# A change to a kernel

A Trainium2 kernel in raw Bass. Each change is traced through the code before it is run; then its result is given, and at the end why.

## The inputs

From the reference program:

~~~python
D_MODEL = 2048
BATCH = 1
SEQ = 256
DEPTH = 2
N_A = DEPTH // 2
N_B = DEPTH - N_A
A_QK_DIM = 128
A_V_DIM = 2 * A_QK_DIM
A_HEADS = D_MODEL // A_V_DIM
A_WIDTH = A_HEADS * A_V_DIM
B_HEAD_DIM = 128
B_HEADS = D_MODEL // B_HEAD_DIM
B_WIDTH = B_HEADS * B_HEAD_DIM
BLOCK = 128
NEG = -1e30
EPS = 1e-5
DN_ALPHA = (2.0 * DEPTH) ** 0.25
DN_BETA = (8.0 * DEPTH) ** -0.25
DEPTH_2 = 1
GRID_W = 64
CTX_LEN = 256
N_MIXERS = 2
S5_GROUP = 16
S5_GROUPS = D_MODEL // S5_GROUP
S5_STATE = 64
S5_DT_MIN = 0.001
S5_DT_MAX = 0.1
HG_HEADS = 16
HG_DK = D_MODEL // HG_HEADS
HG_DV = D_MODEL // HG_HEADS
HG_CHUNK = 32
MLP_HIDDEN = 4 * D_MODEL
NORM_EPS = 1e-6
_drawn_inputs = setup_inputs
def setup_inputs(seed=0):
    out = dict(first_inputs(seed))
    for name, value in second_inputs(seed + 1).items():
        if name != "x":
            out[name + "_2"] = value
    return out
def setup_inputs(seed=0):
    import zlib
    import numpy as np
    out = dict(_drawn_inputs(seed))
    spreads = {}
    factors = {'b_mod': 5.731,
     'a_lam_q1': 7.892,
     'a_lam_k1': 8.0,
     'a_lam_q2': 8.0,
     'a_lam_k2': 6.597,
     'a_subln_g': 25.873,
     'kv_b_mod': 8.0,
     'ctx_2': 83.456,
     'c_ctx_2': 158.848,
     'norm_mix_pre_2': 3.799,
     'norm_mix_post_2': 4.011,
     'norm_mlp_pre_2': 3.584,
     'norm_mlp_post_2': 4.133,
     's5_a_re_2': 200.0,
     's5_a_im_2': 3.732,
     's5_log_dt_2': 4.764,
     's5_b_re_2': 4.348,
     's5_b_im_2': 4.294,
     's5_c_re_2': 4.315,
     's5_c_im_2': 4.269}
    for name, (base, spread) in spreads.items():
        noise = np.random.default_rng([zlib.crc32(name.encode()), seed]).standard_normal(out[name].shape)
        drawn = base * np.exp(spread * noise) if base else spread * noise
        out[name] = __import__('jax').numpy.asarray(drawn.astype(out[name].dtype))
    for name, factor in factors.items():
        out[name] = (out[name] * factor).astype(out[name].dtype)
    return out
~~~

## The kernel

This version passes the check below. Parts that the changes do not touch are left out, as marked.

~~~python
import math
from contextlib import ExitStack
import concourse.bass as bass
from concourse import mybir
F32 = mybir.dt.float32
ALU = mybir.AluOpType
ACT = mybir.ActivationFunctionType
AX = mybir.AxisListType.X
MUL, ADD, SUB, MAX, MIN = ALU.mult, ALU.add, ALU.subtract, ALU.max, ALU.min
D = 2048
KT = 16
ALPHA = 4.0 ** 0.25
LAM_INIT = 0.8 - 0.6 * math.exp(-0.3 * 0)
QK_SCALE = 128.0 ** -0.5
GELU_C = math.sqrt(2.0 / math.pi)
NSLOT = 3
SLOTF = 4096
DOUBLINGS = 10
class Queue:
    def __init__(self, sem):
        self.sem, self.n, self.items, self.seen = sem, 0, [], {}
    def wait(self, *tokens):
        for tok in tokens:
            if tok is None:
                continue
            if not isinstance(tok[-1], int):
                self.wait(*tok)
                continue
            sem, val = tok
            if self.seen.get(id(sem), 0) < val:
                self.seen[id(sem)] = val
                self.items.append(lambda e, s=sem, v=val: e.wait_ge(s, v))
    def do(self, fn, *tokens, inc=True):
        self.wait(*tokens)
        if inc:
            self.n += 1
            self.items.append(lambda e, f=fn: f(e).then_inc(self.sem, 1))
        else:
            self.items.append(fn)
        return (self.sem, self.n)
    @property
    def t(self):
        return (self.sem, self.n)
    def run(self, e):
        for f in self.items:
            f(e)
def pipeline(n, stages):
    for t in range(n + len(stages) - 1):
        for s in range(len(stages) - 1, -1, -1):
            if 0 <= t - s < n:
                stages[s](t - s)
def build(nc, A, out):
    with ExitStack() as ctx:
        sem = lambda name: ctx.enter_context(nc.semaphore(name))
        P, V, S, G = (Queue(sem(n)) for n in ("s_pe", "s_dve", "s_act", "s_pool"))
        SP = Queue(sem("s_sp"))
        dma_count = {}
        def dma(q, dst, src, s, *tokens):
            q.wait(*tokens)
            dma_count[s] = dma_count.get(s, 0) + 16
            q.items.append(lambda e: e.dma_start(dst, src).then_inc(sems[s], 16))
            return (sems[s], dma_count[s])
        sems = {n: sem("d_" + n) for n in (
            ["rows", "x", "ctx", "lam", "sub", "b", "c", "ar", "ai", "dt", "hc", "ms", "cl0", "cl1", "kk", "out", "bc0", "bc1", "zf", "qkv", "sd"]
            + ["ringx"] + [f"st{i}" for i in range(4)] + ["at0", "at1", "at3", "p0", "p1", "p2", "p3", "x1"]
            + [f"ring{i}" for i in range(NSLOT)])}
        sb = lambda name, n: ctx.enter_context(nc.sbuf_tensor(name, [128, n], F32))
        ring = sb("ring", NSLOT * SLOTF)
        AR = sb("arena", 28672)
        LT = sb("LT", 2 * 128 * 17)
        L1, L2 = LT[:, 0:2304], LT[:, 2304:4352]
        MSB = sb("MSB", 2048)
        BBD = sb("BBD", 512)
        sm = sb("sm", 16 * 128)
        ident = sb("ident", 128)
        cols = sb("cols", 512)
        MODC = sb("MODC", 416)
        SF = sb("SF", 256 * 2)
        LR8 = sb("LR8", 256)
        LS8 = sb("LS8", 256)
        st = sb("st", 256)
        ACC = sb("ACC", 512)
        SUBG = sb("SUBG", 256)
        banks = [ctx.enter_context(nc.psum_tensor(f"bank{i}", [128, 512], F32)) for i in range(8)]
        m_state_d = nc.dram_tensor("m_state", [128, 128 * 256], F32).ap()
        cl_d = nc.dram_tensor("cl_out", [128, 128 * 256], F32).ap()
        proj_d = [nc.dram_tensor(f"proj{i}", [128, 4096], F32).ap() for i in range(4)]
        toep_d = nc.dram_tensor("toep", [8, 16, 128, 128], F32).ap()
        def reg(off, n):
            return AR[:, off:off + n]
        slots = [{"ap": ring[:, i * SLOTF:(i + 1) * SLOTF], "sem": f"ring{i}", "free": None} for i in range(NSLOT)]
        turn_of = {"n": 0}
        def next_slot():
            sl = slots[turn_of["n"] % len(slots)]
            turn_of["n"] += 1
            return sl
        def add_slot(ap, *tokens):
            k = turn_of["n"] % len(slots)
            slots[:] = slots[k:] + slots[:k]
            slots.insert(0, {"ap": ap, "sem": "ringx", "free": tokens})
            turn_of["n"] = 0
        def drop_slot():
            k = turn_of["n"] % len(slots)
            slots[:] = slots[k:] + slots[:k]
            turn_of["n"] = 0
            x_ = next(sl for sl in slots if sl["sem"] == "ringx")
            slots.remove(x_)
            return x_["free"]
        def load(src):
            sl = next_slot()
            n = 1
            for d_ in src.shape[1:]:
                n *= d_
            tv = sl["ap"][:, 0:n]
            if len(src.shape) == 3:
                tv = tv.rearrange("p (a b) -> p a b", a=src.shape[1])
            return sl, tv, dma(SP, tv, src, sl["sem"], sl["free"])
        def load_w(W, k0, n0, n=256):
            return load(W[k0:k0 + 2048, n0:n0 + n].rearrange("(k p) n -> p k n", p=128))
        def take(fn):
            return fn()
        def release(i, tok):
            i["free"] = tok
        bank_free = [None] * 8
        turn = {}
        def bank(group):
            k = turn.get(group, 0)
            turn[group] = k + 1
            i = group[k % len(group)]
            return i, banks[i], bank_free[i]
        GA = (0, 1, 2)
        GB = (3, 4)
        GC = (5, 6)
        def mm(o, l, r, start, stop, *w, inc=False):
            return P.do(lambda e: e.matmul(o, l, r, start=start, stop=stop, skip_group_check=True), *w, inc=inc)
        def tr(o, i, *w, inc=False, k=128):
            idn = ident[0:k, 0:k]
            return P.do(lambda e: e.transpose(o, i, idn), *w, inc=inc)
        def tt(q, o, a, b, op, *w):
            return q.do(lambda e: e.tensor_tensor(o, a, b, op), *w)
        def ts(q, o, a, s1, s2, o1, o2, *w):
            if s2 is None:
                return q.do(lambda e: e.tensor_scalar(o, a, s1, None, o1), *w)
            return q.do(lambda e: e.tensor_scalar(o, a, s1, s2, o1, o2), *w)
        def stt(o, a, s, b, o1, o2, *w):
            return V.do(lambda e: e.scalar_tensor_tensor(out=o, in0=a, scalar=s, in1=b, op0=o1, op1=o2), *w)
        def act(o, i, f, *w, **kw):
            return S.do(lambda e: e.activation(o, i, f, **kw), *w)
        def recip(o, a, *w):
            return V.do(lambda e: e.reciprocal(o, a), *w)
        def copy(q, o, a, *w):
            if q is S:
                return S.do(lambda e: e.copy(o, a), *w)
            return q.do(lambda e: e.tensor_copy(o, a), *w)
        def rsqrt(o, v, tmp, *w):
            a = act(tmp, v, ACT.Ln, *w)
            b = act(o, tmp, ACT.Exp, a, scale=-0.5)
            tt(V, tmp, o, o, MUL, b)
            tt(V, tmp, tmp, v, MUL, V.t)
            ts(V, tmp, tmp, -0.5, 1.5, MUL, ADD, V.t)
            return tt(V, o, o, tmp, MUL, V.t)
# ... lines 162 to 164 left out
        vecs = [("c", A["c"].rearrange("a (r n) -> (a r) n", n=128), 16),
# ... lines 166 to 171 left out
                ("npost", A["norm_mix_post_2"].rearrange("l (r n) -> (l r) n", n=128), 16),
                ("mpre", A["norm_mlp_pre_2"].rearrange("l (r n) -> (l r) n", n=128), 16),
                ("mpost", A["norm_mlp_post_2"].rearrange("l (r n) -> (l r) n", n=128), 16)]
        col = {}
        pos = 0
        rows_base = 0
        for name, src, n in vecs:
            col[name] = pos
            r = 0
            while r < n:
                tile, p0 = (pos + r) // 128, (pos + r) % 128
                m = min(n - r, 128 - p0)
                rows_tok = dma(SP, reg(rows_base + tile * 128, 128)[p0:p0 + m, :], src[r:r + m, :], "rows")
                r += m
            pos += n
# ... lines 187 to 195 left out
        for tile in range((ncol + 127) // 128):
            m = min(128, ncol - tile * 128)
            i, b, fr = bank(GA)
            t = tr(b[:, 0:m], reg(rows_base + tile * 128, 128)[0:m, :], rows_tok, id_tok, fr, inc=True, k=m)
            bank_free[i] = copy(V, cols[:, tile * 128:tile * 128 + m], b[:, 0:m], t)
        rows_read = P.t
        def C(name, a=0, n=16):
            return cols[:, col[name] + a:col[name] + a + n]
        cact = sm[:, 15 * 128:15 * 128 + 48]
        tmp = sm[:, 15 * 128 + 48:15 * 128 + 96]
        ts(V, tmp, C("c", 0, 48), -80.0, None, MAX, None, V.t)
        t = act(tmp, tmp, ACT.Exp, V.t, scale=-1.0)
        ts(V, tmp, tmp, 1.0, None, ADD, None, t)
        recip(tmp, tmp, V.t)
        cact_tok = tt(V, cact, tmp, C("c", 0, 48), MUL, V.t)
        cpair = cact[:, 16:48].rearrange("p (v k) -> p k v", v=2)
        MB0 = banks[7]
        m_off = {"m2": 0, "m2x": 96, "m0": 128, "kv": 176, "m1": 208}
        mod_tok = {}
        ones = sm[:, 14 * 128:14 * 128 + 1]
        ones_tok = V.do(lambda e: e.memset(ones, 1.0))
        acc_free = [None, None]
        wm, wm2 = A["w_mod"], A["w_mod_2"][0]
        groups = [("m0s", wm[0], "m0", 0, 32, "bm", 0), ("m2a", wm2, "m2", 0, 32, "bm2", 0),
                  ("m0g", wm[0], "m0", 32, 48, "bm", 0), ("m1s", wm[1], "m1", 0, 32, "bm", 48),
                  ("kv", A["kv_w_mod"], "kv", 0, 32, "bkv", 0), ("m1g", wm[1], "m1", 32, 48, "bm", 48), ("m2b", wm2, "m2", 32, 80, "bm2", 0),
                  ("m2c", wm2, "m2", 80, 96, "bm2", 0)]
        jobs = [(g, nt) for g in groups for nt in range(g[3], g[4], 2)]
        def mod(n=1, dve=False):
            for _ in range(n):
                mod_sums()
                if not jobs:
                    return
                (name, W, dst, nt0, nt1, bias, boff), nt = jobs.pop(0)
                base = m_off[dst]
                c0 = 0 if dst in ("m0", "m1") or dst == "kv" else 16
                i, w, tok = take(lambda: load_w(W, 0, 128 * nt))
                if name != "m2a" and dve:
                    h = mod.turn % 2
                    mod.turn += 1
                    a = mod.room[h]
                    ends = [None] * len(a)
                    for k in range(KT):
                        c_ = k % len(a)
                        if k < len(a):
                            ends[c_] = ts(V, a[c_], w[:, k, :], cact[:, c0 + k:c0 + k + 1], None, MUL, None, tok,
                                          acc_free[h], cact_tok)
                        else:
                            ends[c_] = stt(a[c_], w[:, k, :], cact[:, c0 + k:c0 + k + 1], a[c_], MUL, ADD, ends[c_])
                    release(i, V.t)
                    mod.pending.append((h, a, base + nt, V.t))
                else:
                    for j in range(2):
                        for k in range(KT):
                            if name == "m2a":
                                o, r = MB0[:, 256 + 2 * (nt + j):258 + 2 * (nt + j)], cpair[:, k, :]
                            else:
                                o, r = MB0[:, base + nt + j:base + nt + j + 1], cact[:, c0 + k:c0 + k + 1]
                            t = mm(o, w[:, k, j * 128:(j + 1) * 128], r, k == 0, k == KT - 1, tok, cact_tok,
                                   inc=(j == 1 and k == KT - 1))
                    release(i, t)
                if nt + 2 == nt1:
                    mod_sums()
                    if name == "m2a":
                        pr = MB0[:, 256:320].rearrange("p (n v) -> p v n", v=2)
                        tt(V, MODC[:, 0:32], pr[:, 0, :], C(bias, 0, 32), ADD, P.t)
                        tt(V, MODC[:, 96:128], pr[:, 1, :], C(bias, 0, 32), ADD)
                    else:
                        tt(V, MODC[:, base + nt0:base + nt1], MB0[:, base + nt0:base + nt1],
                           C(bias, boff + nt0, nt1 - nt0), ADD, P.t)
                    mod_tok[name] = V.t
                    P.wait(V.t)
        mod.turn = 0
        mod.pending = []
        mod.room = [[reg(4096 + 512 * h, 256), reg(4096 + 512 * h + 256, 256)] for h in range(2)]
        def mod_sums():
            for h, a, o, at in mod.pending:
                for j in range(2):
                    for n, x_ in enumerate(a):
                        acc_free[h] = mm(MB0[:, o + j:o + j + 1], x_[:, 128 * j:128 * j + 128], ones, n == 0,
                                         n == len(a) - 1, at, ones_tok, inc=(n == len(a) - 1))
            mod.pending = []
        def mod_until(name, **kw):
            while name not in mod_tok:
                mod(1, **kw)
        def M(name, a, n=16):
            return MODC[:, m_off[name] + a:m_off[name] + a + n]
        def bcast(dst, colap, *w):
            toks = []
            for q in range(4):
                i, b, fr = bank(GC)
                for j in range(4):
                    k = 4 * q + j
                    t = mm(b[:, 128 * j:128 * j + 128], colap[:, k:k + 1].to_broadcast([128, 128]), ident[:, :],
                           True, True, fr, *w, inc=(j == 3))
                bank_free[i] = copy(S, dst[:, 512 * q:512 * q + 512], b[:, :], t, *w)
            return bank_free[i]
        def x_transposed(src, dst, acol_, bcol_, *w):
            for k2 in range(8):
                i, b, fr = bank(GA)
                for j in range(2):
                    for t2 in range(2):
                        k = 2 * k2 + j
                        t = tr(b[:, 256 * j + 128 * t2:256 * j + 128 * t2 + 128], src[:, t2, 128 * k:128 * k + 128],
                               fr, *w, inc=(j == 1 and t2 == 1))
                for j in range(2):
                    k = 2 * k2 + j
                    if k2 % 2 == 0:
                        tok = ts(V, dst[:, k, :], b[:, 256 * j:256 * j + 256], acol_[:, k:k + 1], bcol_[:, k:k + 1],
                                 MUL, ADD, t, *w)
                    else:
                        tok2 = act(dst[:, k, :], b[:, 256 * j:256 * j + 256], ACT.Identity, t, *w,
                                   scale=acol_[:, k:k + 1], bias=bcol_[:, k:k + 1])
                bank_free[i] = V.t if k2 % 2 == 0 else S.t
            return tok, tok2
        R1, R2, R3, R4, R5 = 0, 4096, 8192, 12288, 16384
        def rms_stat(xv, junk, slot, eps, *w):
            for t2 in range(2):
                a = act(junk, xv[:, t2, :], ACT.Square, *w, S.t, accum_out=st[:, slot + 2 + t2:slot + 3 + t2])
            ts(V, st[:, slot + 2:slot + 4], st[:, slot + 2:slot + 4], 1.0 / D, eps, MUL, ADD, S.t)
            return rsqrt(st[:, slot:slot + 2], st[:, slot + 2:slot + 4], st[:, slot + 4:slot + 6], V.t)
        def make_u(xv, hv, rslot, abc, bbc, hc, hc2, U, step, *w):
            pe, pm, arrived = [None, None], [None, None], {}
            def rows(pc):
                cs = slice(256 * pc, 256 * pc + 256)
                hb = hc[:, 2048 * (pc % 2):2048 * (pc % 2) + 2048].rearrange("p (q n) -> p q n", q=8)
                for t2 in range(2):
                    stt(hv[:, t2, cs], xv[:, t2, cs], st[:, rslot + t2:rslot + t2 + 1], abc[:, cs], MUL, MUL, *w)
                for t2 in range(2):
                    tt(V, hv[:, t2, cs], hv[:, t2, cs], bbc[:, cs], ADD, V.t)
                for t2 in range(2):
                    arrived[pc] = dma(S, hb[16 * t2:16 * t2 + 16, :, :], hv[:, t2, cs], f"at{pc % 2}", V.t, pm[pc % 2])
# ... lines 328 to 348 left out
            return S.t
        def by_pair(dst, src, s_, q_, *w):
            n = dst.shape[1] // 2
            for d_ in range(2):
                for g2 in range(2):
                    tok = dma(q_, dst[64 * d_:64 * d_ + 64, n * g2:n * g2 + n], src[d_, 64 * g2:64 * g2 + 64], s_, *w)
            return tok
        hT = reg(24576, 4096).rearrange("p (k n) -> p k n", k=16)
# ... lines 357 to 360 left out
        for r_, nm in enumerate(("re", "im")):
# ... lines 362 to 366 left out
        mod.room = [[ACC[:, 0:256]], [ACC[:, 256:512]]]
# ... lines 368 to 378 left out
        gx = ACC
        def project(pnl):
            which, loc = pnl // 8, pnl % 8
            sbi = stage["n"] % len(stage["bufs"])
# ... lines 383 to 418 left out
        GXB = MSB[:, 1536:2048]
# ... lines 420 to 475 left out
        bank_free[i] = copy(V, sm[:, 0:512], b[:, :], t)
# ... lines 477 to 504 left out
        def to_state(raw_fn, dst, tok, *w):
            for r_ in range(2):
                for h4 in range(4):
                    i, b, fr = bank(GA)
                    for j in range(4):
                        for g2 in range(2):
                            t = mm(b[64 * g2:64 * g2 + 64, 128 * j:128 * j + 128], raw_fn(r_, g2, 4 * h4 + j),
                                   ident[:, :], True, True, tok, fr, inc=(j == 3 and g2 == 1))
                    bank_free[i] = copy(S, dst[:, r_, :, 4 * h4:4 * h4 + 4].rearrange("p d h -> p h d"),
                                        b[:, :].rearrange("p (h d) -> p h d", h=4), t, *w)
            return bank_free[i]
# ... lines 516 to 521 left out
        def bcw(x):
            return x.unsqueeze(2).to_broadcast([128, 128, 16])
# ... lines 524 to 530 left out
        def cmul(xr, xi, Lv, T, d0, outr, outi, t1, t2, neg, w_r, w_i):
            o4 = lambda y: y.rearrange("p (d t h) -> p d t h", d=8, t=T)
            for k in range(0, 8, 8):
                X = lambda x: x[:, d0:d0 + 8, :].unsqueeze(2).to_broadcast([128, 8, T, 16])
# ... lines 535 to 560 left out
        KK = reg(R1, 3840).rearrange("p (a j h) -> p a j h", a=16, j=15)
# ... lines 562 to 628 left out
        for t2 in range(2):
# ... lines 630 to 659 left out
        U = reg(R4, 4096).rearrange("p (g c) -> p g c", c=32)
# ... lines 661 to 669 left out
        rt = rms_stat(ctxv, hc[:, 0:2048], 0, 1e-6, ctx_tok, slot_read)
# ... lines 671 to 682 left out
        GXB = reg(R1 + 2048, 512)
        S.wait(stage["after"])
        pend["bl_free"] = (P.t, V.t, S.t, G.t)
        pend["ms"] = old_stage
        def bl_make(ch):
            return cmul(Bb[:, 0], Bb[:, 1], L2v, 8, 8 * ch, blr, bli, bt1, bt2, False,
                        (pend["bl_free"],), (pend["bl_free"],))[1]
# ... lines 690 to 703 left out
        def bl_v(ch):
            pend["v_pe"], pend["v_tok"] = v_matmuls(vmat, U, 8 * ch, Vc[:, :, :, 8 * ch:8 * ch + 8],
                                                    pend["ms_ready"], u_tok)
# ... lines 707 to 722 left out
        def chunk_step(cur, nxt, vk, *w, q=V):
            tt(q, t_1, cur, LR8[:, :], MUL, q.t, *w)
            tt(q, l_swap(t_2), l_swap(cur)[:, ::-1, :], l_swap(LS8[:, :]), MUL)
            tt(q, t_1, t_1, vk, ADD, q.t)
            return tt(q, nxt, t_1, t_2, ADD, q.t)
        scan = {"cur": stA, "nxt": stB, "k": 0}
        def scan_ctx(n):
            for k in range(scan["k"], min(scan["k"] + n, 32)):
                chunk_step(scan["cur"], scan["nxt"], Vc[:, k].rearrange("p r d -> p (r d)"), v_ctx)
                scan["cur"], scan["nxt"], scan["k"] = scan["nxt"], scan["cur"], k + 1
        V.do(lambda e: e.memset(stA, 0.0))
        xv = reg(0, 4096).rearrange("p (t n) -> p t n", t=2)
# ... lines 735 to 740 left out
        bcA, bcB = reg(12288, 2048), reg(14336, 2048)
        phase0 = (V.t, P.t, S.t, cl_all, ms_all)
        q_tok = dma(SP, reg(8192, 4096), proj_d[0], "p0", phase0, proj_tok[0])
# ... lines 744 to 746 left out
        g_tok = dma(SP, reg(0, 4096), proj_d[3], "p3", stage_read, proj_tok[3])
        V.wait(phase0)
        S.wait(phase0)
        def plus1(dst, a, *w):
            return ts(V, dst, a, 1.0, None, ADD, None, *w)
        def dense_T(hin, W, n0, npan, dst_fn, *w, side=None):
            for pnl in range(npan):
                i, wt, tok = take(lambda: load_w(W, 0, n0 + 256 * pnl))
                bi, b, fr = bank(GA)
                P.wait(fr, *w)
                for j in range(2):
                    for k in range(KT):
                        t = mm(b[:, 256 * j:256 * j + 256], wt[:, k, 128 * j:128 * j + 128], hin[:, k, :],
                               k == 0, k == KT - 1, tok, inc=(j == 1 and k == KT - 1))
                release(i, t)
                bank_free[bi] = dst_fn(pnl, b[:, :].rearrange("p (j n) -> p j n", j=2), t)
                if side:
                    side()
        def dense_N(hin, W, n0, npan, dst_fn, *w, kslots=1, side=None):
            for pnl in range(npan):
                bb = [bank(GB), bank(GC)] if kslots > 1 else [bank(GB), bank(GB)]
                for ks in range(kslots):
                    i, wt, tok = take(lambda: load_w(W, 2048 * ks, n0 + 256 * pnl))
                    for t2 in range(2):
                        bi, b, fr = bb[t2]
                        for k in range(KT):
                            t = mm(b[:, 0:256], hin[:, ks * KT + k, 128 * t2:128 * t2 + 128], wt[:, k, :],
                                   ks == 0 and k == 0, ks == kslots - 1 and k == KT - 1, tok, fr, *w,
                                   inc=(k == KT - 1))
                        if ks == kslots - 1:
                            bank_free[bi] = dst_fn(pnl, t2, b[:, 0:256], t)
                    release(i, t)
                if side:
                    side()
        def silu_panel(dst, ps, tk, ex, extra=None):
            t = act(ex, ps, ACT.Sigmoid, tk, V.t)
            if extra is not None:
                tt(V, ex, ex, extra, MUL, t)
                t = V.t
            return tt(V, dst, ps, ex, MUL, t)
        def put_q(pnl, b, t):
            return S.do(lambda e: e.mul(qT[:, 2 * pnl:2 * pnl + 2, :], b, QK_SCALE), t)
        def put_k(pnl, b, t):
            return copy(V, kT[:, 2 * pnl:2 * pnl + 2, :], b, t)
        def put_v(pnl, t2, b, t):
            return copy(S, vN[:, t2, 256 * pnl:256 * pnl + 256], b, t)
        exb = MSB[:, 0:256]
        h_dead = P.t
        NBUF = 3
# ... lines 796 to 800 left out
        def items_a(i):
            return i // 2, i % 2
        def a_scores(i):
            h, t2 = items_a(i)
            w_ = 128 * (t2 + 1)
            bi, b, fr = bank(GA)
            for c in range(2):
                t = mm(b[:, 256 * c:256 * c + w_], qT[:, 2 * h + c, 128 * t2:128 * t2 + 128],
                       kT[:, 2 * h + c, 0:w_], True, True, fr, q_tok, k_tok, inc=(c == 1))
            info[i] = {"b": bi, "s": t}
# ... lines 811 to 828 left out
        def a_mix(i):
            h, t2 = items_a(i)
            w_ = 128 * (t2 + 1)
            n = info[i]
            p = wk[:, i % NBUF, :].rearrange("p (c s) -> p c s", c=2)[:, :, 0:w_]
            sb_ = stat[:, 6 * (i % NBUF):6 * (i % NBUF) + 6]
            recip(sb_[:, 4:6], sb_[:, 2:4], n["e"])
            tt(V, sb_[:, 5:6], sb_[:, 5:6], nlam, MUL, V.t)
            ts(V, p[:, 0, :], p[:, 0, :], sb_[:, 4:5], None, MUL, None, V.t)
            n["a"] = stt(p[:, 0, :], p[:, 1, :], sb_[:, 5:6], p[:, 0, :], MUL, ADD, V.t)
        def a_turn(i):
            h, t2 = items_a(i)
            n = info[i]
            p = wk[:, i % NBUF, 0:256]
            bi, b, fr = bank(GB)
            for s in range(t2 + 1):
                t = tr(b[:, 128 * s:128 * s + 128], p[:, 128 * s:128 * s + 128], n["a"], fr, inc=(s == t2))
            n["tr"] = t
            w_ = 128 * (t2 + 1)
            bank_free[bi] = copy(V, aT_[:, i % NBUF * 2:i % NBUF * 2 + 2, :].rearrange("p a b -> p (a b)")[:, 0:w_],
                                 b[:, 0:w_], t, info.get(i - NBUF, {}).get("pv"))
            n["aT"] = bank_free[bi]
# ... lines 851 to 871 left out
        x_tok = dma(G, xv, A["x"][0].rearrange("(t p) n -> p t n", p=128), "x1", V.t)
        def to_T(src, dst, *w):
            for k2 in range(8):
                i, b, fr = bank(GA)
                for j in range(2):
                    for t2 in range(2):
                        k = 2 * k2 + j
                        t = tr(b[:, 256 * j + 128 * t2:256 * j + 128 * t2 + 128], src[:, t2, 128 * k:128 * k + 128],
                               fr, *w, inc=(j == 1 and t2 == 1))
                q_ = V if k2 % 2 else S
                bank_free[i] = copy(q_, dst[:, 2 * k2:2 * k2 + 2, :], b[:, :].rearrange("p (j n) -> p j n", j=2),
                                    t, *w)
            return V.t, S.t
        oT = qT
        toks = to_T(oN, oT, V.t, P.t)
        dmod = lambda: mod(1, dve=True)
        def residual(toks, W, gdone, side=None):
            def put(pnl, t2, b, t):
                cs = slice(256 * pnl, 256 * pnl + 256)
                tmp_ = MSB[:, 256 * t2:256 * t2 + 256]
                r = tt(V, tmp_, b, bcA[:, cs], MUL, t, gdone, V.t)
                stt(xv[:, t2, cs], xv[:, t2, cs], ALPHA, tmp_, MUL, ADD, V.t)
                return r
            dense_N(oT, W, 0, 8, put, *toks, side=side)
            return V.t
        def layer_norm(l, *w):
# ... lines 898 to 907 left out
            for t2 in range(2):
                for hf in range(2):
                    cs = slice(1024 * hf, 1024 * hf + 1024)
                    ts(V, xv[:, t2, cs], xv[:, t2, cs], mv[:, t2, 0:1], st[:, 6 + t2:7 + t2], SUB, MUL, V.t)
                    tt(V, xv[:, t2, cs], xv[:, t2, cs], bcA[:, cs], MUL, V.t, lg)
                    tt(V, xv[:, t2, cs], xv[:, t2, cs], bcB[:, cs], ADD, V.t, lb)
            return V.t
        mod_until("m0g", dve=True)
        gb = bcast(bcA, M("m0", 32), mod_tok["m0g"], P.t)
        residual((toks, x_tok), A["a_w_out"][0], gb, side=lambda: (dmod(), scan_ctx(4)))
        xt = layer_norm(0, V.t)
        gN = reg(20480, 4096).rearrange("p (t n) -> p t n", t=2)
        add_slot(reg(16384, 4096), V.t)
        h1 = hT
        mod_until("m1s", dve=True)
        sc2 = st[:, 110:126]
        plus1(sc2, M("m1", 16), xt, P.t, S.t)
        toks = x_transposed(xv, h1, sc2, M("m1", 0), V.t, P.t)
        dense_T(h1, A["b_w_in"][0], 0, 8, put_q, *toks, side=dmod)
        q_tok = S.t
        def put_g2(pnl, t2, b, t):
            return silu_panel(gN[:, t2, 256 * pnl:256 * pnl + 256], b, t, exb)
        dense_N(h1, A["b_w_in"][0], 2048, 8, put_g2, *toks, side=dmod)
        g_tok = V.t
        mod_until("kv", dve=True)
        plus1(sc2, M("kv", 16), V.t, P.t, S.t)
        toks = x_transposed(xv, h1, sc2, M("kv", 0), V.t, P.t)
        dense_T(h1, A["kv_w"], 0, 8, put_k, *toks, side=dmod)
        k_tok = V.t
        dense_N(h1, A["kv_w"], 2048, 8, put_v, *toks, side=dmod)
        v_tok = S.t
        zw = sm[:, 768:1024].rearrange("p (k n) -> p k n", k=16)
# ... lines 940 to 945 left out
        for t2 in range(2):
            for k in range(KT):
                t = mm(b[:, 16 * t2:16 * t2 + 16], h1[:, k, 128 * t2:128 * t2 + 128], zw[:, k, :], k == 0, k == KT - 1,
                       fr, zf_tok, *toks, inc=(t2 == 1 and k == KT - 1))
        bz = b[:, 0:32].rearrange("p (t h) -> p t h", t=2)
        zz = sm[:, 1120:1152].rearrange("p (t h) -> p t h", t=2)
        bank_free[bi] = tt(V, zz, bz, bf.unsqueeze(1).to_broadcast([128, 2, 16]), ADD, t, zf_tok)
        ts(V, tz, zz, -1.0, None, MUL, None, V.t)
        tt(V, tz, tz, zz, MIN, V.t)
        t = act(tz, tz, ACT.Exp, V.t)
        t = act(tz, tz, ACT.Ln, t, bias=1.0)
        ts(V, lf, zz, 0.0, None, MIN, None, V.t)
        tt(V, lf, lf, tz, SUB, V.t, t)
        nFT = sm[:, 1408:1664]
        bi, b, fr = bank(GA)
        for s in range(2):
            t = mm(b[0:16, 0:256], lf[:, s, :], tri[:, s, :], s == 0, s == 1, V.t, fr, mask_tok, inc=(s == 1))
        bank_free[bi] = ts(V, nFT[0:16, :], b[0:16, 0:256], -1.0, None, MUL, None, t)
        FN = sm[:, 1664:1696].rearrange("p (t h) -> p t h", t=2)
        bi, b, fr = bank(GA)
        for t2 in range(2):
            for s_ in range(t2 + 1):
                t = mm(b[:, 16 * t2:16 * t2 + 16], tri[:, s_, 128 * t2:128 * t2 + 128], lf[:, s_, :], s_ == 0, s_ == t2,
                       fr, inc=(s_ == t2))
        bank_free[bi] = copy(V, FN, b[:, 0:32].rearrange("p (t h) -> p t h", t=2), t)
        f_tok = V.t
        h_dead = P.t
        info.clear()
        wk2 = L2[:, 0:1024].rearrange("p (i x) -> p i x", i=4)
        stat2 = st[:, 128:144]
        def f_scores(i):
            h, t2 = i // 2, i % 2
            w_ = 128 * (t2 + 1)
            bi, b, fr = bank(GA)
            sel = ident[0:16, h:h + 1]
            mm(b[:, 0:w_], qT[:, h, 128 * t2:128 * t2 + 128], kT[:, h, 0:w_], True, False, fr, q_tok, k_tok, f_tok)
            t = mm(b[:, 0:w_], sel.to_broadcast([16, 128]), nFT[0:16, 0:w_], False, True, inc=True)
            info[i] = {"b": bi, "s": t}
        def f_soft(i):
            h, t2 = i // 2, i % 2
            w_ = 128 * (t2 + 1)
            n = info[i]
            p = wk2[:, i % 4, 0:w_]
            s_ = stat2[:, 4 * (i % 4):4 * (i % 4) + 4]
            bank_free[n["b"]] = stt(p, banks[n["b"]][:, 0:w_], FN[:, t2, h:h + 1], negm[:, t2, 0:w_], ADD, ADD,
                                    n["s"], mask_tok, info.get(i - 4, {}).get("tr"), V.t)
            V.do(lambda e: e.tensor_reduce(s_[:, 0:1], p, AX, MAX, negate=True), V.t, info.get(i - 4, {}).get("o"))
            act(p, p, ACT.Exp, V.t, bias=s_[:, 0:1], accum_out=s_[:, 1:2])
            n["e"] = S.t
        def f_turn(i):
            h, t2 = i // 2, i % 2
            w_ = 128 * (t2 + 1)
            n = info[i]
            p = wk2[:, i % 4, 0:w_]
            bi, b, fr = bank(GB)
            for s in range(t2 + 1):
                t = tr(b[:, 128 * s:128 * s + 128], p[:, 128 * s:128 * s + 128], n["e"], fr, inc=(s == t2))
            n["tr"] = t
            bank_free[bi] = copy(S, aT_[:, i % 3 * 2:i % 3 * 2 + 2, :].rearrange("p a b -> p (a b)")[:, 0:w_],
                                 b[:, 0:w_], t, info.get(i - 3, {}).get("pv"))
            n["aT"] = bank_free[bi]
        def f_out(i):
# ... lines 1008 to 1011 left out
            for s in range(t2 + 1):
                t = mm(b[:, 0:128], av[:, 128 * s:128 * s + 128], vN[:, s, 128 * h:128 * h + 128],
                       s == 0, s == t2, n["aT"], fr, v_tok, inc=(s == t2))
            n["pv"] = t
            s_ = stat2[:, 4 * (i % 4):4 * (i % 4) + 4]
            recip(s_[:, 2:3], s_[:, 1:2], n["e"])
            cs = slice(128 * h, 128 * h + 128)
            bank_free[bi] = stt(oN[:, t2, cs], b[:, 0:128], s_[:, 2:3], gN[:, t2, cs], MUL, MUL, V.t, t, h_dead, g_tok)
            n["o"] = V.t
        pipeline(32, [f_scores, f_soft, f_turn, f_out])
        toks = to_T(oN, oT, V.t, P.t)
        gb = bcast(bcA, M("m1", 32), mod_tok["m1g"], V.t, P.t)
        abc, bbc = reg(24576, 2048), reg(26624, 2048)
        a1 = bcast(abc, acol2, P.t)
        a2 = bcast(bbc, M("m2", 0))
        residual(toks, A["b_w_out"][0], gb, side=dmod)
        slot_read = drop_slot()
        xt = layer_norm(1, V.t)
        everything = (V.t, P.t, S.t, G.t)
        def load_cl(n):
            i = next_slot()
            t_ = i["ap"]
            dma(SP, t_[:, 0:2048], cl_d[:, n * 2048:(n + 1) * 2048], i["sem"], i["free"])
            tok = dma(SP, t_[:, 2048:4096], cl_d[:, 16384 + n * 2048:16384 + (n + 1) * 2048], i["sem"])
            return i, t_.rearrange("p (b d r x) -> p b d r x", b=2, d=8, r=2), tok
        def load_toep(n):
            i = next_slot()
            t_ = i["ap"][:, 0:2048].rearrange("p (g x) -> p g x", x=128)
            for qq in range(8):
                src = toep_d[qq].rearrange("a (b h) x -> h (a b) x", h=16)[:, 16 * n:16 * n + 16, :]
                tok = dma(SP, t_[16 * qq:16 * qq + 16, :, :], src, i["sem"], i["free"])
            return i, t_, tok
        SP.wait(ms_all, cl_all, kk_all)
        hcL, hc2L = reg(4096, 4096), reg(8192, 4096)
        hL = reg(16384, 4096).rearrange("p (t n) -> p t n", t=2)
        UL = LT[:, 0:4096].rearrange("p (g c) -> p g c", c=32)
        VL = reg(20480, 8192).rearrange("p (f k r d) -> p f k r d", f=2, k=32, r=2)
        rt = rms_stat(xv, reg(12288, 2048), 0, 1e-6, *everything)
        u_tok = make_u(xv, hL, 0, abc, bbc, hcL, hc2L, UL, lambda i: None, a1, a2, rt, *everything, slot_read)
        u_read = (V.t, P.t, u_tok)
        S.wait(u_read)
        v_half = {}
        def v_part(f):
            for d_ in range(2):
                for sl in range(2):
                    d0 = 64 * d_ + 32 * f + 16 * sl
                    i, wt, tok = take(lambda: load(m_state_d[:, d0 * 256:d0 * 256 + 4096]))
                    mv = wt.rearrange("p (d r m) -> p d r m", d=16, r=2)
                    for hf in range(2):
                        c0 = 32 * d_ + 16 * sl + 8 * hf
                        t, v_half[f] = v_matmuls(mv[:, 8 * hf:8 * hf + 8], UL, d0 + 8 * hf,
                                                 VL[:, f, :, :, c0:c0 + 8], tok, u_tok)
                        if hf:
                            release(i, t)
                        yield
        Sb = reg(4096, 16384).rearrange("p (r v d g c) -> p r v d g c", r=2, v=2, d=64, g=2)
# ... lines 1068 to 1070 left out
        s_tok, scan_done = {}, {}
        def scan_part(f, side, at):
            half = lambda y: y.rearrange("p (r v d) -> p r v d", r=2, v=2)[:, :, :, 32 * f:32 * f + 32]
            cur, nxt = stA, stB
            saved = None
            hs = slice(32 * f, 32 * f + 32)
            for k in range(32):
                for g2 in range(2):
                    pp = slice(64 * g2, 64 * g2 + 64)
                    c3 = half(cur)[pp]
                    copy(S, Sb[pp, :, 0, hs, g2, k], c3[:, :, 0], V.t, u_read)
# ... lines 1082 to 1090 left out
                if k % at == at - 1:
                    next(side, None)
            s_tok[f], scan_done[f] = S.t, V.t
            for _ in side:
                pass
        Y = reg(20480, 8192).rearrange("p (k q g h) -> p k q g h", k=8, q=8, g=8)
        def y_part(f):
            for q in range(4 * f, 4 * f + 4):
                i1, cl, tok1 = take(lambda: load_cl(q))
                i2, wt, tok2 = take(lambda: load_toep(q))
                for g4 in range(2):
                    bi, b, fr = bank(GA)
                    for j in range(4):
# ... lines 1104 to 1106 left out
                        for d_ in range(2):
                            for r_ in range(2):
                                mm(o, SbD[:, r_, 64 * d_ + gp, :, :].rearrange("p g c -> p (g c)"),
                                   cl[:, d_, gg, r_, :], d_ == 0 and r_ == 0, False, tok1, fr, s_tok[f], z0)
                        for g2 in range(2):
                            t = mm(b[32 * g2:32 * g2 + 32, 128 * j:128 * j + 128], UL[:, gp + 64 * g2, :],
                                   wt[:, 2 * gg + g2, :], False, True, tok2, inc=(j == 3 and g2 == 1))
                    bank_free[bi] = copy(V if f and g4 else S,
                                         Y[0:64, q, :, 4 * g4:4 * g4 + 4, :].rearrange("p q g h -> p g q h"),
                                         b[0:64, :].rearrange("p (g q h) -> p g q h", g=4, q=8), t, scan_done[f])
                    if g4:
                        release(i1, t)
                        release(i2, t)
                    yield
        for _ in v_part(0):
# ... lines 1122 to 1124 left out
        for _ in y_part(1):
            pass
        y_tok = (V.t, S.t, P.t)
        zT = reg(4096, 4096).rearrange("p (k n) -> p k n", k=16)
        for k8 in range(8):
            bi, b, fr = bank(GA)
            for q in range(8):
                t = tr(b[:, 64 * q:64 * q + 64], Y[0:64, k8, q, :, :].rearrange("p g h -> p (g h)"), fr, y_tok, inc=(q == 7), k=64)
            bv = b[:, :].rearrange("p (q g c) -> p q g c", q=8, g=2)
            ends = []
            for g2 in range(2):
                ends.append(copy(S if k8 % 2 else V, zT[:, 8 * g2 + k8, :].rearrange("p (c q) -> p q c", q=8), bv[:, :, g2, :],
                                 t, y_tok))
            bank_free[bi] = tuple(ends)
        z_tok = (V.t, S.t, P.t)
        for q in range(4):
            z = reg(4096 + 1024 * q, 1024)
            e_ = reg(8192 + 1024 * q, 1024)
            tt(V, e_, z, z, MUL, z_tok)
            ts(V, e_, e_, 0.044715, 1.0, MUL, ADD, V.t)
            tt(V, e_, e_, z, MUL, V.t)
            t = act(e_, e_, ACT.Sigmoid, V.t, scale=2.0 * GELU_C)
            tt(V, z, z, e_, MUL, t)
        gelu_tok = V.t
        aN = reg(12288, 4096).rearrange("p (t n) -> p t n", t=2)
        def put_a(pnl, t2, b, t):
            return copy(S, aN[:, t2, 256 * pnl:256 * pnl + 256], b, t, z_tok)
        dense_N(zT, A["s5_w_glu_2"][0], 0, 8, put_a, gelu_tok, side=dmod)
        a_tok = S.t
        def put_mix(pnl, t2, b, t):
            t = act(exb, b, ACT.Sigmoid, t, V.t)
            o = aN[:, t2, 256 * pnl:256 * pnl + 256]
            tt(V, o, o, exb, MUL, t, a_tok)
            return t
        dense_N(zT, A["s5_w_glu_2"][0], 2048, 8, put_mix, gelu_tok, side=dmod)
        mod_until("m2b", dve=True)
        pcol = st[:, 64:80]
        tt(V, pcol, M("m2", 32), C("npost"), MUL, V.t)
        bcA = reg(24576, 2048)
        gb = bcast(bcA, pcol, V.t, z_tok)
        rt = rms_stat(aN, reg(16384, 2048), 0, 1e-6, V.t)
        tmpN = reg(4096, 4096).rearrange("p (t n) -> p t n", t=2)
        glu_read = P.t
        for t2 in range(2):
            for hf in range(2):
                cs = slice(1024 * hf, 1024 * hf + 1024)
                stt(tmpN[:, t2, cs], aN[:, t2, cs], st[:, t2:t2 + 1], bcA[:, cs], MUL, MUL, rt, gb, glu_read)
                tt(V, xv[:, t2, cs], xv[:, t2, cs], tmpN[:, t2, cs], ADD, V.t)
        rt = rms_stat(xv, reg(16384, 2048), 0, 1e-6, V.t)
        for t2 in range(2):
            ts(V, tmpN[:, t2, :], xv[:, t2, :], st[:, t2:t2 + 1], None, MUL, None, rt)
        stt(pcol, M("m2", 64), 1.0, C("mpre"), ADD, MUL, P.t, V.t)
        h2T = reg(20480, 4096).rearrange("p (k n) -> p k n", k=16)
        toks = x_transposed(tmpN, h2T, pcol, M("m2", 48), V.t)
        hid = reg(4096, 16384).rearrange("p (k n) -> p k n", k=64)
        dead = (P.t, V.t, S.t)
        def put_h(pnl, b, t):
            o = hid[:, 2 * pnl:2 * pnl + 2, :]
            r = act(o, b, ACT.Relu, t, dead)
            tt(G, o, o, o, MUL, r)
            return r
        dense_T(h2T, A["w_mlp_in_2"][0], 0, 32, put_h, *toks, side=dmod)
        mod_until("m2c", dve=True)
        pcol2 = st[:, 80:96]
        tt(V, pcol2, M("m2", 80), C("mpost"), MUL)
        gb = bcast(bcA, pcol2, V.t, rt)
        yN = reg(20480, 4096).rearrange("p (t n) -> p t n", t=2)
        h2_read = P.t
        def put_y(pnl, t2, b, t):
            return copy(V if t2 else S, yN[:, t2, 256 * pnl:256 * pnl + 256], b, t, h2_read)
        dense_N(hid, A["w_mlp_out_2"][0], 0, 8, put_y, G.t, kslots=4)
        rt = rms_stat(yN, reg(26624, 2048), 0, 1e-6, V.t, S.t)
        out_v = out[0].rearrange("(t p) n -> p t n", p=128)
        for t2 in range(2):
            stt(yN[:, t2, :], yN[:, t2, :], st[:, t2:t2 + 1], bcA, MUL, MUL, rt, gb)
            o_t = tt(V, xv[:, t2, :], xv[:, t2, :], yN[:, t2, :], ADD, V.t)
            o_tok = dma(SP, out_v[:, t2, :], xv[:, t2, :], "out", o_t)
        SP.wait(o_tok, V.t, S.t, P.t, G.t)
        assert not jobs and not mod.pending
        block = ctx.enter_context(nc.Block())
        @block.sync
        def _(e):
            SP.run(e)
        @block.gpsimd
        def _(e):
            G.run(e)
        @block.scalar
        def _(e):
            S.run(e)
        @block.vector
        def _(e):
            V.run(e)
        @block.tensor
        def _(e):
            P.run(e)
_INS = ["x", "c", "w_mod", "b_mod", "ln_g", "ln_b", "a_w_in", "a_w_out", "a_lam_q1", "a_lam_k1", "a_lam_q2",
        "a_lam_k2", "a_subln_g", "kv_w_mod", "kv_b_mod", "kv_w", "kv_b_f", "b_w_in", "b_w_out", "c_2", "ctx_2",
        "c_ctx_2", "w_mod_2", "b_mod_2", "norm_mix_pre_2", "norm_mix_post_2", "norm_mlp_pre_2", "norm_mlp_post_2",
        "w_mlp_in_2", "w_mlp_out_2", "s5_a_re_2", "s5_a_im_2", "s5_log_dt_2", "s5_b_re_2", "s5_b_im_2",
        "s5_c_re_2", "s5_c_im_2", "s5_d_2", "s5_w_glu_2"]
def kernel(**inputs):
    import numpy as _np
    import concourse.bacc as _bacc
    from concourse.bass_utils import run_bass_kernel_spmd as _run
    nc = _bacc.Bacc("TRN2", target_bir_lowering=False, num_devices=1)
    arrays, args = {}, {}
    for name in _INS:
        a = _np.ascontiguousarray(inputs[name])
        arrays[f"in_{name}"] = a
        args[name] = nc.dram_tensor(f"in_{name}", a.shape, mybir.dt.from_np(a.dtype), kind="ExternalInput").ap()
    out = nc.dram_tensor("out_0", (1, 256, 2048), F32, kind="ExternalOutput").ap()
    build(nc, args, out)
    r = _run(nc, [arrays], core_ids=[0])
    return r.results[0]["out_0"]
~~~

## The check

Each version is built for the chip and then run in the instruction-level simulator with its race detector on. The run must end, and the outputs must be finite and agree with the reference within bounds. A version can fail by a data race, a semaphore race, a deadlock, NaN or inf, wrong values, a read of memory that it has not written, or a refusal by the build. The simulator fills memory that was never written with NaN and refuses most reads of bytes that still belong to an earlier tile.

## Change 1, to the kernel above

~~~diff
--- before.py
+++ after.py
@@ -3,6 +3,7 @@
 import concourse.bass as bass
 from concourse import mybir
 F32 = mybir.dt.float32
+F32R = mybir.dt.float32r
 ALU = mybir.AluOpType
 ACT = mybir.ActivationFunctionType
 AX = mybir.AxisListType.X
@@ -66,11 +67,6 @@
             + [f"ring{i}" for i in range(NSLOT)])}
         sb = lambda name, n: ctx.enter_context(nc.sbuf_tensor(name, [128, n], F32))
         ring = sb("ring", NSLOT * SLOTF)
-        AR = sb("arena", 28672)
-        LT = sb("LT", 2 * 128 * 17)
-        L1, L2 = LT[:, 0:2304], LT[:, 2304:4352]
-        MSB = sb("MSB", 2048)
-        BBD = sb("BBD", 512)
         sm = sb("sm", 16 * 128)
         ident = sb("ident", 128)
         cols = sb("cols", 512)
@@ -80,7 +76,14 @@
         LS8 = sb("LS8", 256)
         st = sb("st", 256)
         ACC = sb("ACC", 512)
-        SUBG = sb("SUBG", 256)
+        first = ctx.enter_context(ExitStack())
+        sb1 = lambda name, n: first.enter_context(nc.sbuf_tensor(name, [128, n], F32))
+        AR = sb1("arena", 28672)
+        LT = sb1("LT", 2 * 128 * 17)
+        L1, L2 = LT[:, 0:2304], LT[:, 2304:4352]
+        MSB = sb1("MSB", 2048)
+        BBD = sb1("BBD", 512)
+        SUBG = sb1("SUBG", 256)
         banks = [ctx.enter_context(nc.psum_tensor(f"bank{i}", [128, 512], F32)) for i in range(8)]
         m_state_d = nc.dram_tensor("m_state", [128, 128 * 256], F32).ap()
         cl_d = nc.dram_tensor("cl_out", [128, 128 * 256], F32).ap()
@@ -1174,26 +1177,115 @@
         for t2 in range(2):
             ts(V, tmpN[:, t2, :], xv[:, t2, :], st[:, t2:t2 + 1], None, MUL, None, rt)
         stt(pcol, M("m2", 64), 1.0, C("mpre"), ADD, MUL, P.t, V.t)
-        h2T = reg(20480, 4096).rearrange("p (k n) -> p k n", k=16)
-        toks = x_transposed(tmpN, h2T, pcol, M("m2", 48), V.t)
-        hid = reg(4096, 16384).rearrange("p (k n) -> p k n", k=64)
-        dead = (P.t, V.t, S.t)
-        def put_h(pnl, b, t):
-            o = hid[:, 2 * pnl:2 * pnl + 2, :]
-            r = act(o, b, ACT.Relu, t, dead)
-            tt(G, o, o, o, MUL, r)
-            return r
-        dense_T(h2T, A["w_mlp_in_2"][0], 0, 32, put_h, *toks, side=dmod)
+        dead = (P.t, V.t, S.t, G.t)
+        raw = reg(20480, 4096).rearrange("p (k n) -> p k n", k=16)
+        first.close()
+        sbr = lambda name, n: ctx.enter_context(nc.sbuf_tensor(name, [128, n], F32R))
+        sb("x_stays", 4096)
+        HH, HL, DH, DL = (sbr(n_, 4096) for n_ in ("in_hi", "in_lo", "hid_hi", "hid_lo"))
+        Y = sb("y_mlp", 4096)
+        bcB = sb("bcB", 2048)
+        SQ = sb("sq", 1024)
+        WHI, WLO = sbr("w_hi", 4096), sbr("w_lo", 4096)
+        by_k = lambda a: a[:, :].rearrange("p (k n) -> p k n", k=16)
+        HHk, HLk, DHk, DLk, WHk, WLk = (by_k(a) for a in (HH, HL, DH, DL, WHI, WLO))
+        yN = Y[:, :].rearrange("p (t n) -> p t n", t=2)
+        def split(hi, lo, src, *w):
+            h = copy(S, hi, src, *w)
+            return h, tt(V, lo, src, hi, SUB, h, *w)
+        steps = []
+        for g in range(4):
+            for p in range(8):
+                steps.append(("in", g, p))
+            for p in range(8):
+                steps.append(("out", g, p))
+        q_free = [dead] * 4
+        q_tok = [None] * 4
+        pair_free = [(bank_free[2 * i], bank_free[2 * i + 1]) for i in range(3)]
+        hid_tok = [None] * 8
+        h_tok = [None] * 4
+        y_tok = [None] * 8
+        sq_free = [None, None]
+        now = {}
+        def split_w(n, q):
+            if n >= len(steps):
+                return
+            kind, g, p = steps[n]
+            if q == 0:
+                if kind == "in":
+                    now["w"] = take(lambda: load_w(A["w_mlp_in_2"][0], 0, 2048 * g + 256 * p))
+                else:
+                    now["w"] = take(lambda: load_w(A["w_mlp_out_2"][0], 2048 * g, 256 * p))
+            i, wt, tok = now["w"]
+            ks = slice(4 * q, 4 * q + 4)
+            q_tok[q] = split(WHk[:, ks, :], WLk[:, ks, :], wt[:, ks, :], tok, q_free[q])
+            if q == 3:
+                release(i, (V.t, S.t))
+        def multiply(n, q):
+            kind, g, p = steps[n]
+            pr = n % 3
+            a_hi, a_lo = (HHk, HLk) if kind == "in" else (DHk, DLk)
+            w_ = (h_tok[q],) if kind == "in" else (hid_tok[2 * q], hid_tok[2 * q + 1])
+            P.wait(pair_free[pr], q_tok[q], *w_)
+            for j in range(2):
+                o = banks[2 * pr + j][:, 0:256]
+                for k in range(4 * q, 4 * q + 4):
+                    for m, (wx, ax) in enumerate(((WHk, a_hi), (WHk, a_lo), (WLk, a_hi))):
+                        blk = slice(128 * j, 128 * j + 128)
+                        l_, r_ = (wx[:, k, blk], ax[:, k, :]) if kind == "in" else (ax[:, k, blk], wx[:, k, :])
+                        t = mm(o, l_, r_, k == 0 and m == 0, k == KT - 1 and m == 2,
+                               inc=(j == 1 and k == 4 * q + 3 and m == 2))
+            q_free[q] = t
+            return t
+        def finish(n, t):
+            kind, g, p = steps[n]
+            pr = n % 3
+            for j in range(2):
+                b = banks[2 * pr + j][:, 0:256]
+                if kind == "in":
+                    act(SQ[:, 512 * (p % 2) + 256 * j:512 * (p % 2) + 256 * j + 256], b, ACT.Relu, t, dead,
+                        sq_free[p % 2])
+                else:
+                    o = yN[:, j, 256 * p:256 * p + 256]
+                    if g == 0:
+                        y_tok[p] = copy(V, o, b, t, h_tok)
+                    else:
+                        y_tok[p] = tt(V, o, b, o, ADD, t, y_tok[p])
+            if kind == "in":
+                pair_free[pr] = S.t
+                sq = SQ[:, 512 * (p % 2):512 * (p % 2) + 512]
+                t = tt(V, sq, sq, sq, MUL, S.t)
+                sq3 = sq.rearrange("p (k n) -> p k n", k=2)
+                hid_tok[p] = split(DHk[:, 2 * p:2 * p + 2, :], DLk[:, 2 * p:2 * p + 2, :], sq3, t)
+                sq_free[p % 2] = V.t
+            else:
+                pair_free[pr] = V.t
+        for q in range(4):
+            split_w(0, q)
+        stt(pcol, M("m2", 64), 1.0, C("mpre"), ADD, MUL, dead)
+        toks = x_transposed(tmpN, raw, pcol, M("m2", 48), V.t)
+        pair_free[0] = (pair_free[0], bank_free[0], bank_free[1])
+        pair_free[1] = (pair_free[1], bank_free[2], bank_free[3])
+        for q in range(4):
+            ks = slice(4 * q, 4 * q + 4)
+            h_tok[q] = split(HHk[:, ks, :], HLk[:, ks, :], raw[:, ks, :], toks, P.t)
+        last = None
+        for n in range(len(steps)):
+            for q in range(4):
+                t = multiply(n, q)
+                if q == 0 and n:
+                    finish(n - 1, last)
+                split_w(n + 1, q)
+            last = t
+            if n % 4 == 1:
+                mod(1, dve=True)
+        finish(len(steps) - 1, last)
         mod_until("m2c", dve=True)
         pcol2 = st[:, 80:96]
         tt(V, pcol2, M("m2", 80), C("mpost"), MUL)
+        bcA = bcB[:, :]
         gb = bcast(bcA, pcol2, V.t, rt)
-        yN = reg(20480, 4096).rearrange("p (t n) -> p t n", t=2)
-        h2_read = P.t
-        def put_y(pnl, t2, b, t):
-            return copy(V if t2 else S, yN[:, t2, 256 * pnl:256 * pnl + 256], b, t, h2_read)
-        dense_N(hid, A["w_mlp_out_2"][0], 0, 8, put_y, G.t, kslots=4)
-        rt = rms_stat(yN, reg(26624, 2048), 0, 1e-6, V.t, S.t)
+        rt = rms_stat(yN, ring[:, 0:2048], 0, 1e-6, V.t, S.t)
         out_v = out[0].rearrange("(t p) n -> p t n", p=128)
         for t2 in range(2):
             stt(yN[:, t2, :], yN[:, t2, :], st[:, t2:t2 + 1], bcA, MUL, MUL, rt, gb)
~~~

### Trace

1. Hunks in order.
- Adds `F32R = mybir.dt.float32r`.
- Moves `AR`, `LT`, `MSB`, `BBD`, `SUBG` into an inner stack `first`, allocated after `ACC`.
- Replaces the MLP. `first.close()` frees those tensors. New tensors are `x_stays`, `HH`, `HL`, `DH`, `DL`, `WHI`, `WLO` (the six in float32r), `Y`, `bcB`, `SQ`. `split` writes hi on ScalarE and lo on VectorE. There are 64 steps with matmuls into banks 0 to 5, and `mod` runs every fourth step.
- The tail takes `bcA = bcB[:, :]`, and the `rms_stat` junk moves to `ring[:, 0:2048]`.

2. Space, in words per partition.
- Persistent: 12288 + 2048 + 128 + 512 + 416 + 512 + 256 + 256 + 256 + 512 = 17184.
- First phase adds 28672 + 4352 + 2048 + 512 + 256 = 35840, the same set as before.
- Second phase adds 4096 + 16384 + 4096 + 2048 + 1024 + 8192 = 35840.
- The total is 53024 words = 212096 bytes. The Trainium skill page "SBUF — State Buffer" gives about 208 KiB usable, 212992 bytes. Both phases have equal size, so it fits if the freed range is reused.

3. Overlay, if the new tensors start at the old arena base:
- `x_stays` 0:4096 (over `xv`)
- `HH` 4096:8192 (over `tmpN`)
- `HL` 8192:12288, `DH` 12288:16384, `DL` 16384:20480
- `Y` 20480:24576 (over `raw`)
- `bcB` 24576:26624, `SQ` 26624:27648
- `WHI` 27648:31744, `WLO` 31744:35840 (arena tail, `LT`, `MSB`, `BBD`, `SUBG`)

`xv`, `tmpN` and `raw` remain views of `AR`, used after `first.close()`. `x_stays` is never accessed, so `xv` keeps its bytes under the arena name. Whether the builder accepts an access through a released tensor is not shown, and the Trainium skill does not say.

4. Are the handovers ordered?
- `split_w(0, q)` waits on `q_free[q] = dead = (P.t, V.t, S.t, G.t)`, which covers every old user of 27648:35840, including `exb` in `MSB`.
- `HH` overwrites `tmpN` behind `toks, P.t`. The last transpose of `x_transposed` carries `inc=True`, so `P.t` covers the TensorE reads.
- `Y` overwrites `raw` in `copy(V, o, b, t, h_tok)`. `Queue.wait` recurses into the list because `tok[-1]` is a tuple, and `h_tok` holds both readers of `raw`.
- `raw` is written by `x_transposed` and read by `split` under the same arena name before `Y` is first written.
- `HL`, `DH`, `DL` and `SQ` are written on ScalarE and VectorE after both have waited on `dead`.
Each new name is written before it is read.

5. Weight quarters. In step n, `multiply(n, q)` sets `q_free[q] = t`, and `split_w(n + 1, q)` follows, waiting on it. `multiply(n + 1, q)` waits on `q_tok[q]`, the pair (hi, lo). The ring slot is released with `(V.t, S.t)` after quarter 3, and the next `load` on that slot waits on `sl["free"]`. Within `split`, the VectorE subtraction waits on `h`. For n = 63, `split_w(64, q)` returns at once.

6. Banks. Step n uses banks `2*(n%3)` and `2*(n%3)+1`: step 0 uses 0 and 1, step 1 uses 2 and 3, step 2 uses 4 and 5, and step 3 returns to 0 and 1.
- `finish(0)` is emitted in step 1 and sets `pair_free[0] = S.t` before `multiply(3, 0)` waits on it.
- `start` holds only at `k == 0 and m == 0`, and each j has its own bank, so no group clears another's bits.
- `pair_free[0]` and `[1]` are extended with the `bank_free` values left by `x_transposed` (GA, banks 0 to 2).
- The tail `bcast` uses GC. Bank 5 was last read in `finish(62)` on VectorE (62 % 3 = 2), and `bcast(bcA, pcol2, V.t, rt)` passes a later `V.t` to its matmuls.
The bank waits close.

7. Hidden tiles. Steps 8 to 15 read all of `DH` and `DL`. Step 16 is ("in", 1, 0), and `finish(16, last)` waits on the matmul token of step 16, which follows step 15 on TensorE, where matmuls complete in order. The `split` into `DHk[:, 0:2]` hangs on `act`, then `tt`, then `copy`, so the overwrite is ordered. `finish(7)` is emitted after `multiply(8, 0)`, which needs only `hid_tok[0]` and `[1]`; `hid_tok[7]` is set before `multiply(8, 3)`. `sq_free[p % 2] = V.t` is the lo token, itself behind the hi copy.

8. Indices. "in" loads columns `2048*g + 256*p`, with a maximum of 6144 + 1792 + 256 = 8192. "out" loads rows `2048*g`. Output `o` of an "in" step is features by 256 tokens, matching `DHk[:, 2p + j, :]`. The "out" step gives tokens of block j by 256 columns into `yN[:, j, ...]`, summed over g. `pcol` is rewritten with the same value behind `dead`. The product hi·hi + hi·lo + lo·hi drops only lo·lo.

9. Tail junk. `act(junk, ..., *w, S.t)` writes `ring[:, 0:2048]` behind `V.t, S.t`. Slot readers are ScalarE and VectorE in `split` and `mod(dve=True)`. TensorE reads slots only in earlier phases, which ScalarE has passed through `dead`. Each DMA into the slot was awaited by VectorE, and the last split loads by ScalarE, so ScalarE is ordered behind them through `V.t`. The removed `put_h` took the GpSimd work away, and the final `G.t` still names an earlier, reached count.

10. Operand legality of float32r.
- ScalarE `copy` writes float32r from float32.
- `tt(V, lo, src, hi, SUB, ...)` reads `hi` as float32r on VectorE, mixed with a float32 input, and writes float32r.
- All matmul operands are float32r tensors produced by compute engines.
The Trainium skill page "DMA: Bandwidth & Descriptors" says a float32r DMA destination casts and needs GpSimd. No DMA here targets one, since the ring stays float32. On compute-engine reads of float32r the Trainium skill does not say. Element size and alignment match at 4 bytes, and the matmul output is 256 fp32 columns.

11. Weighing. No printed line shows a missing wait, a cycle or an index error. The riskiest ordered access is the first write of `Y` over `raw`, closed by `h_tok` in `copy(V, o, b, t, h_tok)`. Next is the rewrite of `DH`, closed by the matmul token `t` in `finish`. The open risks are not decided by the printed lines. In order of meeting, they are a build refusal over arena views used after `first.close()` or over float32r operands, then a simulator refusal of reads through overlapping names. The forecast is a pass, with a build refusal as the leading alternative.

Verdict before the run: it passes the check (chance of passing: 57 in 100).

### Result

The version passed the check.

## Why change 1 passed

A near version read memory that it had not written, or went out of bounds:

~~~text
RuntimeError: Attempt to read data for sbuf tensor x_mlp (id: 21) accessed memory that's potentially conflicting with
  - arena (line 80, 
~~~

From that version to this one:

~~~diff
--- before.py
+++ after.py
@@ -1182,5 +1182,5 @@
         first.close()
         sbr = lambda name, n: ctx.enter_context(nc.sbuf_tensor(name, [128, n], F32R))
-        x_mlp = sb("x_mlp", 4096)
+        sb("x_stays", 4096)
         HH, HL, DH, DL = (sbr(n_, 4096) for n_ in ("in_hi", "in_lo", "hid_hi", "hid_lo"))
         Y = sb("y_mlp", 4096)
@@ -1188,5 +1188,4 @@
         SQ = sb("sq", 1024)
         WHI, WLO = sbr("w_hi", 4096), sbr("w_lo", 4096)
-        xv = x_mlp[:, :].rearrange("p (t n) -> p t n", t=2)
         by_k = lambda a: a[:, :].rearrange("p (k n) -> p k n", k=16)
         HHk, HLk, DHk, DLk, WHk, WLk = (by_k(a) for a in (HH, HL, DH, DL, WHI, WLO))
~~~

The change held where bytes pass from the released arena to new tensor names. After `first.close()` the first new allocation is 4096 words, the size of `xv = reg(0, 4096)`, and the near version's message places it on arena bytes. `xv` holds the residual, written under the name `arena` and read again in the tail by `tt(V, xv[:, t2, :], xv[:, t2, :], yN[:, t2, :], ADD, V.t)`.

This version has `sb("x_stays", 4096)` and discards the handle. Nothing writes that range under a new name, and `xv` stays an arena view, so the tail reads under the name that wrote.

The near version had `x_mlp = sb("x_mlp", 4096)` and rebound `xv = x_mlp[:, :].rearrange("p (t n) -> p t n", t=2)`. No line writes `x_mlp` before its first read, which in the printed code is that tail `tt`. The message reports a read of `x_mlp` "potentially conflicting with" `arena`.

The deciding rule comes from the message and the check: most reads are refused while their bytes still belong to an earlier tensor. The other new tensors obey it, since each is written first: `HH`, `HL`, `DH`, `DL`, `WHI` and `WLO` by `split`, `SQ` by `act`, `Y` by `copy(V, o, b, t, h_tok)`, `bcB` by `bcast`. Whether the near version would have read the right values on a chip is not run.

The trace in hindsight. Steps 3 and 4 decided it: `x_stays` is never accessed, `xv` keeps the arena name, and each new tensor is written before it is read. One line of step 10 is false as written: only the matmuls in `multiply` take float32r operands, while those in `mod_sums` and `bcast` stay float32. The sums recount: 17184 + 35840 = 53024 words, 212096 bytes.

Step 3 rested on a guess, that new tensors start at the old arena base; the near version's message shows only that the first allocation overlaps `arena`, and the pass shows that no written new tensor covered `xv`. Step 2 rested on reuse of the freed range.

The pass settles, for the build and the simulator only, that arena views work after `first.close()` and that the float32r operands on ScalarE, VectorE and TensorE are accepted. Neither was run on a chip.

To carry over. When a change frees SBUF tensors and allocates new ones over the same bytes, check that each new name is written before it is read, and that data meant to survive is still read through the name that wrote it, with its range untouched until its last read.
